# A change to a kernel

A Trainium2 kernel in Tile for eight cores. Each change is traced through the code before it is run; then its result is given, and at the end why.

## The inputs

From the reference program:

~~~python
D_MODEL = 1024
BATCH = 1
SEQ = 1024
DEPTH = 1
SSM_EXPAND = 2
SSM_D_INNER = SSM_EXPAND * D_MODEL
SSM_HEAD_DIM = 64
SSM_HEADS = SSM_D_INNER // SSM_HEAD_DIM
SSM_GROUPS = 8
SSM_STATE = 128
SSM_CONV = 4
SSM_CHUNK = 256
SSM_XBC = SSM_D_INNER + 2 * SSM_GROUPS * SSM_STATE
SC_WIDTH = D_MODEL
SC_CONV = 3
D_IN_PROJ = SSM_D_INNER + SSM_XBC + SSM_HEADS + 4 * SC_WIDTH
SPLIT_Z = SSM_D_INNER
SPLIT_XBC = SPLIT_Z + SSM_XBC
SPLIT_DT = SPLIT_XBC + SSM_HEADS
SPLIT_SCB = SPLIT_DT + SC_WIDTH
SPLIT_SCC = SPLIT_SCB + SC_WIDTH
SPLIT_SCX = SPLIT_SCC + SC_WIDTH
N_BRANCH = 2
DN_ALPHA = (2 * DEPTH) ** 0.25
DN_BETA = (8 * DEPTH) ** -0.25
LN_EPS = 1e-5
RMS_EPS = 1e-5
DT_MIN = 1e-3
DT_MAX = 1e-1
kernel_name = "hybrid_ssd_shortconv_gated_merge"
_drawn_inputs = setup_float32
def setup_float32(seed: int = 0) -> dict:
    key = jax.random.key(0)
    ks = jax.random.split(key, 20)
    f32 = jnp.float32
    nrm = lambda k, shape, sc: jax.random.normal(k, shape, f32) * sc
    u_dt = jax.random.uniform(ks[7], (DEPTH, SSM_HEADS), f32)
    dt0 = jnp.exp(u_dt * (math.log(DT_MAX) - math.log(DT_MIN)) + math.log(DT_MIN))
    dt_bias = dt0 + jnp.log(-jnp.expm1(-dt0))
    return {
        "x": nrm(ks[0], (BATCH, SEQ, D_MODEL), 1.0),
        "c": nrm(ks[1], (BATCH, D_MODEL), 1.0),
        "w_mod": nrm(ks[2], (DEPTH, D_MODEL, 3 * D_MODEL), 0.5 * D_MODEL ** -0.5),
        "b_mod": nrm(ks[3], (DEPTH, 3 * D_MODEL), 0.01),
        "w_in": nrm(ks[4], (DEPTH, D_MODEL, D_IN_PROJ), D_MODEL ** -0.5),
        "conv_ssm_w": nrm(ks[5], (DEPTH, SSM_CONV, SSM_XBC), SSM_CONV ** -0.5),
        "conv_ssm_b": nrm(ks[6], (DEPTH, SSM_XBC), 0.01),
        "dt_bias": dt_bias,
        "a_log": jnp.log(jax.random.uniform(ks[8], (DEPTH, SSM_HEADS), f32, 1.0, 16.0)),
        "d_skip": 1.0 + nrm(ks[9], (DEPTH, SSM_HEADS), 0.1),
        "ssm_norm_w": 1.0 + nrm(ks[10], (DEPTH, SSM_D_INNER), 0.1),
        "conv_sc_w": nrm(ks[11], (DEPTH, SC_CONV, SC_WIDTH), SC_CONV ** -0.5),
        "w_branch_a": nrm(ks[12], (DEPTH, SSM_D_INNER, D_MODEL), DN_BETA * SSM_D_INNER ** -0.5),
        "w_branch_b": nrm(ks[13], (DEPTH, SC_WIDTH, D_MODEL), DN_BETA * SC_WIDTH ** -0.5),
        "w_gate": nrm(ks[14], (DEPTH, D_MODEL, N_BRANCH * D_MODEL), D_MODEL ** -0.5),
        "b_gate": nrm(ks[15], (DEPTH, N_BRANCH * D_MODEL), 0.01),
        "w_out": nrm(ks[16], (DEPTH, D_MODEL, D_MODEL), DN_BETA * D_MODEL ** -0.5),
        "ln_g": 1.0 + nrm(ks[17], (DEPTH, D_MODEL), 0.1),
        "ln_b": nrm(ks[18], (DEPTH, D_MODEL), 0.01),
    }
def setup_float32(seed=0):
    import zlib
    import numpy as np
    out = dict(_drawn_inputs(seed))
    spreads = {}
    factors = {'b_mod': 8.0,
     'conv_ssm_b': 8.0,
     'd_skip': 8.0,
     'ssm_norm_w': 6.386,
     'b_gate': 30.065,
     'ln_b': 5.848}
    for name, (base, spread) in spreads.items():
        noise = np.random.default_rng([zlib.crc32(name.encode()), seed]).standard_normal(out[name].shape)
        drawn = base * np.exp(spread * noise) if base else spread * noise
        out[name] = __import__('jax').numpy.asarray(drawn.astype(out[name].dtype))
    for name, factor in factors.items():
        out[name] = (out[name] * factor).astype(out[name].dtype)
    return out
def setup_inputs():
    return {k: jnp.asarray(v).astype(jnp.bfloat16) for k, v in setup_float32(0).items()}
~~~

## The kernel

This version passes the check below.

~~~python
from concourse import mybir
import concourse.bass as bass
from concourse.libnrt import logical_to_physical_core_id, PhysicalAddress, get_fabric
A = mybir.AluOpType
AF = mybir.ActivationFunctionType
BF = mybir.dt.bfloat16
F32 = mybir.dt.float32
I32 = mybir.dt.int32
AX = mybir.AxisListType
SP = mybir.EngineType.SP
POOL = mybir.EngineType.Pool
ALPHA = 2.0 ** 0.25
ALLC = ("core_a", "core_b", "hbm")
def input_shard_spec():
    return {
        "c": (None, ALLC),
        "w_mod": (None, ALLC, None),
        "dt_bias": (None, ALLC),
        "a_log": (None, ALLC),
        "d_skip": (None, ALLC),
        "ssm_norm_w": (None, ALLC),
        "conv_sc_w": (None, None, ALLC),
    }
def core_address(logical, node):
    return PhysicalAddress.from_phys(
        logical_to_physical_core_id(logical, node, trn_type="TRN2"), node_id=node)
def route_mask(a, b):
    return get_fabric().get_dma_mask(a.rid, int(a.se_id), b.rid, int(b.se_id))
def kernel(tc, ins, outs):
    nc = tc.nc
    groups = [list(range(8))]
    V, S, P, T, SY = nc.vector, nc.scalar, nc.gpsimd, nc.tensor, nc.sync
    def after(a, b, sync=True):
        kind = mybir.DependencyClass.Sync if sync else mybir.DependencyClass.NoSync
        tc.add_manual_dep(a.ins, b.ins.name, mybir.DependencyInfo(kind, mybir.DependencyReason.DATA))
    with tc.sbuf_pool(name="keep", bufs=1) as kp, \
            tc.sbuf_pool(name="work", bufs=2) as wp, \
            tc.psum_pool(name="ps", bufs=1) as pp, \
            tc.manual_schedule(engines={SP}):
        def keep(name, shape, dt=BF):
            return kp.tile(shape, dt, name=name)
        def work(name, shape, dt=BF, bufs=2):
            return wp.tile(shape, dt, name=name, tag=name, bufs=bufs)
        def ps(tag, shape, dt=F32):
            return pp.tile(shape, dt, name="p_" + tag, tag=tag, bufs={"mm": 3, "tr": 2, "cs": 2, "y": 1}[tag])
        modall = keep("modall", [128, 8, 16], F32)
        gatall = keep("gatall", [128, 8, 8], F32)
        ub = keep("ub", [128, 2, 8, 512])
        uT = [ub[:, h] for h in range(2)]
        yrecv = [keep(f"yrecv{h}", [128, 8, 192]) for h in range(2)]
        wa_lo = keep("wa_lo", [128, 8, 1024])
        wa_hi = ub[:].rearrange("p h r f -> p (h r f)").rearrange("p (k n) -> p k n", k=8)
        wo = keep("wo", [128, 8, 1024])
        win = keep("win", [128, 10240])
        fin = [win[:, 4096 * h:4096 * h + 4096].rearrange("p (r f) -> p r f", r=8) for h in range(2)]
        shared = [modall[:], gatall[:]] + uT + [t[:] for t in yrecv]
        with tc.collective(replica_groups=groups, shared_outs=shared, sems=6) as cc:
            def broadcast(slot, out, src, **kw):
                inc = cc.remote_dma_broadcast_einops(out, src, remote_sem=cc.sems[slot], **kw)
                cc.wait_inc(cc.sems[slot], inc, acquire=[out])
            gather_all = dict(repeat="R p f -> S p R f")
            wmod = wo[:, 0:3, :].rearrange("p a b -> p (a b)")
            xo = keep("xo", [128, 1024])
            ccol = keep("ccol", [128, 1])
            S.dma_start(out=wmod[:, 0:1024], in_=ins["w_mod"][0, :, 0:1024])
            S.dma_start(out=ccol[:], in_=ins["c"].rearrange("o p -> p o"))
            S.dma_start(out=wmod[:, 1024:2048], in_=ins["w_mod"][0, :, 1024:2048])
            rows2 = keep("rows2", [45, 128])
            S.dma_start(out=rows2[0:24, :], in_=ins["b_mod"][0].rearrange("(k f) -> k f", f=128))
            S.dma_start(out=rows2[24:40, :], in_=ins["b_gate"][0].rearrange("(k f) -> k f", f=128))
            S.dma_start(out=rows2[40:43, :], in_=ins["conv_sc_w"][0])
            S.dma_start(out=rows2[43:45, :], in_=ins["ssm_norm_w"][0].rearrange("(k f) -> k f", f=128))
            pid = SY.partition_id()
            for h in range(2):
                SY.dma_start(out=xo[64 * h:64 * h + 64, :], in_=ins["x"][0, bass.ds(pid * 64 + 512 * h, 64), :])
            win_d = ins["w_in"][0].rearrange("(k p) n -> p k n", p=128)
            def load_win(off, base, n):
                t = win[:, off:off + 8 * n].rearrange("p (k n) -> p k n", k=8)
                return t, SY.dma_start(out=t, in_=win_d[:, :, bass.ds(pid * n + base, n)])
            w_xs, _ = load_win(0, 2048, 256)
            w_dt = keep("w_dt", [128, 8, 4])
            SY.dma_start(out=w_dt[:], in_=win_d[:, :, bass.ds(pid * 4 + 6144, 4)])
            rows = keep("rows", [20, 128])
            cw, cbi = ins["conv_ssm_w"][0], ins["conv_ssm_b"][0]
            for t in range(2):
                SY.dma_start(out=rows[4 * t:4 * t + 4, :], in_=cw[:, bass.ds(pid * 256 + 128 * t, 128)])
            SY.dma_start(out=rows[8:12, :], in_=cw[:, bass.ds(pid * 128 + 2048, 128)])
            SY.dma_start(out=rows[12:16, :], in_=cw[:, bass.ds(pid * 128 + 3072, 128)])
            SY.dma_start(out=rows[16:18, :], in_=cbi[bass.ds(pid * 256, 256)].rearrange("(k f) -> k f", f=128))
            SY.dma_start(out=rows[18:19, :], in_=cbi[bass.ds(pid * 128 + 2048, 128)].unsqueeze(0))
            SY.dma_start(out=rows[19:20, :], in_=cbi[bass.ds(pid * 128 + 3072, 128)].unsqueeze(0))
            hv = keep("hv", [128, 12])
            for q, nm in enumerate(("dt_bias", "a_log", "d_skip")):
                S.dma_start(out=hv[:, 4 * q:4 * q + 4], in_=ins[nm][0:1, :].broadcast_to([128, 4]))
            ident = keep("ident", [128, 128])
            triu = keep("triu", [128, 128])
            slow = keep("slow", [128, 128])
            ones = keep("ones", [128, 128])
            eps = keep("eps", [128, 1], F32)
            P.memset(ones[:], 1.0)
            def select(dst, src, op, step=1):
                P.affine_select(out=dst, in_=src, pattern=[[step, 128]], compare_op=op, fill=0.0,
                                base=0, channel_multiplier=-step)
            select(ident[:], ones[:], A.is_equal)
            V.memset(eps[:], 1e-5)
            def rsqrt(v, n, iters=2):
                sh = work("rs_sh", [128, 8], I32)
                y = work("rs_y", [128, 8], I32)
                hvv = work("rs_h", [128, 8], F32)
                t = work("rs_t", [128, 8], F32)
                V.tensor_scalar(sh[:, 0:n], v.bitcast(I32), 1, None, op0=A.logical_shift_right)
                V.tensor_scalar(y[:, 0:n], sh[:, 0:n], -1, 0x5F3759DF, op0=A.mult, op1=A.add)
                V.tensor_scalar(hvv[:, 0:n], v, -0.5, None, op0=A.mult)
                yf = y[:, 0:n].bitcast(F32)
                for _ in range(iters):
                    V.tensor_tensor(t[:, 0:n], yf, yf, op=A.mult)
                    V.tensor_tensor(t[:, 0:n], t[:, 0:n], hvv[:, 0:n], op=A.mult)
                    V.scalar_tensor_tensor(yf, t[:, 0:n], 1.5, yf, op0=A.add, op1=A.mult)
                return yf
            p_mod = ps("cs", [128, 24])
            modv = keep("modv", [128, 24], F32)
            for j in range(16):
                T.matmul(p_mod[:, j:j + 1], wmod[:, 128 * j:128 * j + 128], ccol[:], start=True, stop=True)
            modv_i = V.tensor_copy(modv[:, 0:16], p_mod[:, 0:16])
            broadcast(0, modall[:], modv[:, 0:16], **gather_all)
            st = keep("ln_st", [128, 12], F32)
            mv = keep("ln_mv", [128, 2], F32)
            r = keep("ln_r", [128, 1], F32)
            for q in range(2):
                V.bn_stats(st[:, 6 * q:6 * q + 6], xo[:, 512 * q:512 * q + 512])
            V.bn_aggr(mv[:], st[:])
            S.activation(r[:], mv[:, 1:2], AF.Ln, bias=eps[:])
            S.activation(r[:], r[:], AF.Exp, scale=-0.5)
            xn = keep("xn", [128, 1024])
            for q in range(2):
                V.tensor_scalar(xn[:, 512 * q:512 * q + 512], xo[:, 512 * q:512 * q + 512], mv[:, 0:1], r[:],
                                op0=A.subtract, op1=A.mult)
            pt = ps("tr", [128, 8, 128], BF)
            for k in range(8):
                T.transpose(pt[:, k, :], xn[:, 128 * k:128 * k + 128], ident[:])
            p_r2 = ps("tr", [128, 45], BF)
            T.transpose(p_r2[:], rows2[:], ident[0:45, 0:45])
            col2 = keep("col2", [128, 45], F32)
            V.tensor_copy(col2[:], p_r2[:])
            V.tensor_scalar(col2[:, 8:16], col2[:, 8:16], 1.0, None, op0=A.add)
            scw, nrm = col2[:, 40:43], col2[:, 43:45]
            bgb = keep("bgb", [128, 16])
            V.tensor_copy(bgb[:], col2[:, 24:40])
            ss_ = keep("ss_", [128, 16], F32)
            V.tensor_reduce(ss_[:], modall[:].rearrange("p r f -> p f r"), axis=AX.X, op=A.add)
            V.tensor_tensor(ss_[:], ss_[:], col2[:, 0:16], op=A.add)
            usend = keep("usend", [128, 2, 8, 64])
            last_u = None
            for h in range(2):
                for k in range(8):
                    src = pt[:, k, 64 * h:64 * h + 64]
                    if k % 3 != 2:
                        last_u = V.tensor_scalar(usend[:, h, k, :], src, ss_[:, 8 + k:9 + k], ss_[:, k:k + 1],
                                                 op0=A.mult, op1=A.add)
                    else:
                        S.activation(usend[:, h, k, :], src, AF.Identity, scale=ss_[:, 8 + k:9 + k],
                                     bias=ss_[:, k:k + 1])
                broadcast(1 + h, uT[h], usend[:, h].rearrange("p k t -> p (k t)"), **gather_all)
            uv = [u.rearrange("p r (k t) -> p r k t", t=64) for u in uT]
            w_B, ld = load_win(2048, 4096, 128)
            after(ld, modv_i)
            w_C, ld = load_win(3072, 5120, 128)
            after(ld, last_u)
            w_z, _ = load_win(4096, 0, 256)
            w_sc = [load_win(6144 + 1024 * q, 6176 + 1024 * q, 128)[0] for q in range(4)]
            wg = keep("wg", [128, 8, 2048])
            wgd = ins["w_gate"][0].rearrange("(k p) n -> p k n", p=128)
            SY.dma_start(out=wmod[:, 2048:3072], in_=ins["w_mod"][0, :, 2048:3072])
            for q in range(8):
                SY.dma_start(out=wg[:, :, 256 * q:256 * q + 256], in_=wgd[:, :, 256 * q:256 * q + 256])
            wb = keep("wb", [128, 8, 1024])
            wbd = ins["w_branch_b"][0].rearrange("(k p) n -> p k n", p=128)
            for q in range(4):
                SY.dma_start(out=wb[:, 2 * q:2 * q + 2, :], in_=wbd[:, 2 * q:2 * q + 2, :])
            wad = ins["w_branch_a"][0].rearrange("(k p) n -> p k n", p=128)
            for q in range(4):
                SY.dma_start(out=wa_lo[:, 2 * q:2 * q + 2, :], in_=wad[:, 2 * q:2 * q + 2, :])
            for j in range(16, 24):
                T.matmul(p_mod[:, j:j + 1], wmod[:, 128 * j:128 * j + 128], ccol[:], start=True, stop=True)
            V.tensor_copy(modv[:, 16:24], p_mod[:, 16:24])
            wod = ins["w_out"][0].rearrange("(k p) n -> p k n", p=128)
            for q in range(4):
                SY.dma_start(out=wo[:, 2 * q:2 * q + 2, :], in_=wod[:, 2 * q:2 * q + 2, :])
            lng = keep("lng", [128, 512])
            lnb = keep("lnb", [128, 512])
            for c in range(2):
                cs = slice(512 * c, 512 * c + 512)
                SY.dma_start(out=lng[64 * c:64 * c + 64, :], in_=ins["ln_g"][0:1, cs].broadcast_to([64, 512]))
                SY.dma_start(out=lnb[64 * c:64 * c + 64, :], in_=ins["ln_b"][0:1, cs].broadcast_to([64, 512]))
            select(triu[:], ones[:], A.is_ge)
            select(slow[:], ones[:], A.is_gt, -1)
            p_rows = ps("tr", [128, 20], BF)
            T.transpose(p_rows[:], rows[:], ident[0:20, 0:20])
            col = keep("col", [128, 20], F32)
            V.tensor_copy(col[:], p_rows[:])
            cxw = [[col[:, 4 * t + k:4 * t + k + 1] for k in range(4)] for t in range(4)]
            cxb = [col[:, 16 + t:17 + t] for t in range(4)]
            raw = [keep(f"raw{t}", [128, 515]) for t in range(4)]
            act = [keep(f"act{t}", [128, 1024]) for t in range(4)]
            cx = keep("cx", [128, 1026])
            for t in range(4):
                P.memset(raw[t][:, 0:3], 0.0)
            P.memset(cx[:, 0:2], 0.0)
            wx = [w_xs[:, :, 0:128], w_xs[:, :, 128:256], w_B, w_C]
            zg = keep("zg", [128, 8, 256])
            ysend = [keep(f"ysend{h}", [128, 8, 3, 64]) for h in range(2)]
            silu_gate = []
            def silu(out, in_):
                i = S.activation(out, in_, AF.Silu)
                for g in silu_gate:
                    after(i, g, sync=False)
                return i
            def b512(tag="b512", bufs=6):
                return work(tag, [128, 512], bufs=bufs)
            def proj(w, h):
                p = ps("mm", [128, 512])
                for k in range(8):
                    T.matmul(p[:], w[:, k, :], uv[h][:, :, k, :], start=k == 0, stop=k == 7)
                return p
            def conv_x(t, h):
                p = proj(wx[t], h)
                if h:
                    P.tensor_copy(raw[t][:, 0:3], raw[t][:, 512:515])
                S.activation(raw[t][:, 3:515], p[:], AF.Copy)
                acc = b512()
                S.activation(acc[:], p[:], AF.Identity, scale=cxw[t][3], bias=cxb[t])
                pr = b512("pr", 2)
                P.tensor_scalar(pr[:], raw[t][:, 0:512], cxw[t][0], None, op0=A.mult)
                for k in (2, 1):
                    nxt = b512()
                    V.scalar_tensor_tensor(nxt[:], raw[t][:, k:k + 512], cxw[t][k], acc[:],
                                           op0=A.mult, op1=A.add)
                    acc = nxt
                nxt = b512()
                V.tensor_tensor(nxt[:], acc[:], pr[:], op=A.add)
                return nxt
            def proj_z(h):
                for q in range(2):
                    p = ps("mm", [128, 2, 256])
                    for i in range(2):
                        tt = 4 * q + 2 * i
                        for k in range(8):
                            for c in range(2):
                                T.matmul(p[64 * c:64 * c + 64, i, :], uv[h][:, tt + c, k, :], w_z[:, k, :],
                                         start=k == 0, stop=k == 7)
                    j = 4 * h + 2 * q
                    silu(zg[:, j:j + 2, :], p[:])
            def proj_sc(h):
                o = 512 * h
                pc = proj(w_sc[1], h)
                scc = b512()
                S.activation(scc[:], pc[:], AF.Copy)
                px = proj(w_sc[2], h)
                V.tensor_tensor(cx[:, 2 + o:2 + o + 512], px[:], scc[:], op=A.mult)
                pg = proj(w_sc[3], h)
                g1 = b512()
                silu(g1[:], pg[:])
                acc = b512()
                V.tensor_scalar(acc[:], cx[:, o:o + 512], scw[:, 0:1], None, op0=A.mult)
                for k in range(1, 3):
                    nxt = b512()
                    V.scalar_tensor_tensor(nxt[:], cx[:, o + k:o + k + 512], scw[:, k:k + 1], acc[:],
                                           op0=A.mult, op1=A.add)
                    acc = nxt
                gv = b512()
                V.tensor_tensor(gv[:], g1[:], acc[:], op=A.mult)
                pb = proj(w_sc[0], h)
                V.tensor_tensor(ysend[h][:, :, 2, :], pb[:].rearrange("p (s t) -> p s t", t=64),
                                gv[:].rearrange("p (s t) -> p s t", t=64), op=A.mult)
            L = keep("L", [128, 8, 4, 128])
            def decays():
                p = ps("cs", [128, 8, 4])
                for j in range(8):
                    for k in range(8):
                        for c in range(2):
                            T.matmul(p[64 * c:64 * c + 64, j, :], uv[j // 4][:, 2 * (j % 4) + c, k, :], w_dt[:, k, :],
                                     start=k == 0, stop=k == 7)
                hvf = keep("hvf", [128, 12], F32)
                V.tensor_copy(hvf[:], hv[:])
                ea = keep("ea", [128, 4], F32)
                S.activation(ea[:], hvf[:, 4:8], AF.Exp)
                dtv = keep("dtv", [128, 8, 4], F32)
                bc = lambda ap: ap.unsqueeze(1).broadcast_to([128, 8, 4])
                V.tensor_tensor(dtv[:], p[:], bc(hvf[:, 0:4]), op=A.add)
                na = work("na", [128, 8, 4], F32)
                V.scalar_tensor_tensor(na[:], dtv[:], -1.0, dtv[:], op0=A.mult, op1=A.min)
                S.activation(na[:], na[:], AF.Exp)
                S.activation(na[:], na[:], AF.Ln, bias=1.0)
                V.scalar_tensor_tensor(dtv[:], dtv[:], 0.0, na[:], op0=A.max, op1=A.add)
                am = keep("am", [128, 8, 4])
                V.scalar_tensor_tensor(am[:], dtv[:], -1.0, bc(ea[:]), op0=A.mult, op1=A.mult)
                rhs = []
                for j in range(8):
                    rh = work("rh", [128, 4, 128])
                    (V if j < 5 else P).tensor_tensor(
                        rh[:], triu[:].unsqueeze(1).broadcast_to([128, 4, 128]),
                        am[:, j, :].unsqueeze(2).broadcast_to([128, 4, 128]), op=A.mult)
                    pseg = ps("cs", [128, 4, 128])
                    T.matmul(pseg[:], slow[:], rh[:], start=True, stop=True)
                    last = S.activation(L[:, j], pseg[:], AF.Exp)
                    if j == 0:
                        dth = keep("dth", [128, 8, 4])
                        V.tensor_copy(dth[:], dtv[:])
                        dsk = keep("dsk", [128, 4])
                        V.tensor_copy(dsk[:], hvf[:, 8:12])
                        p2 = ps("tr", [128, 3, 8, 4])
                        for q, m in enumerate((triu, ones, slow)):
                            T.matmul(p2[:, q], m[:], am[:], start=True, stop=True)
                        edt = keep("edt", [128, 3, 8, 4], F32)
                        S.activation(edt[:], p2[:], AF.Exp)
                        tob = keep("tob", [128, 8, 4])
                        V.tensor_copy(tob[:], edt[:, 2])
                silu_gate.append(last)
                return dth, dsk, edt, tob
            states = [None]
            def hb(ap, n=64):
                return ap.unsqueeze(2).broadcast_to([128, 4, n])
            def ssd_chunk(j, ybuf, ss, jj):
                cs = slice(128 * j, 128 * j + 128)
                ptr = ps("tr", [128, 3, 128], BF)
                for q, t in enumerate((0, 1, 2)):
                    T.transpose(ptr[:, q, :], act[t][:, cs], ident[:])
                xb = work("xb", [128, 3, 128])
                S.activation(xb[:], ptr[:], AF.Copy)
                x4 = xb[:, 0:2, :].rearrange("p a (b c) -> p (a b) c", c=64)
                xdt = work("xdt", [128, 4, 64])
                V.tensor_tensor(xdt[:], x4, hb(dth[:, j, :]), op=A.mult)
                xw = work("xw", [128, 4, 64])
                P.tensor_tensor(xw[:], xdt[:], hb(tob[:, j, :]), op=A.mult)
                xd = work("xd", [128, 4, 64])
                P.tensor_tensor(xd[:], x4, hb(dsk[:]), op=A.mult)
                pcs = ps("cs", [128, 128])
                T.matmul(pcs[:], act[2][:, cs], act[3][:, cs], start=True, stop=True)
                cbm = work("cbm", [128, 128])
                V.tensor_tensor(cbm[:], pcs[:], triu[:], op=A.mult)
                M = work("M", [128, 4, 128])
                V.tensor_tensor(M[:], L[:, j], cbm[:].unsqueeze(1).broadcast_to([128, 4, 128]), op=A.mult)
                py = ps("y", [128, 2, 4, 64])
                for h in range(4):
                    T.matmul(py[:, 0, h, :], M[:, h, :], xdt[:, h, :], start=True, stop=True)
                y1 = work("y1", [128, 4, 64])
                if j > 0:
                    T.matmul(py[:, 1], act[3][:, cs], states[-1][:], start=True, stop=True)
                    y0 = work("y0", [128, 4, 64])
                    V.tensor_tensor(y0[:], py[:, 1], hb(edt[:, 0, j, :]), op=A.mult)
                    P.tensor_tensor(xd[:], y0[:], xd[:], op=A.add)
                    V.tensor_tensor(y1[:], py[:, 0], xd[:], op=A.add)
                else:
                    V.tensor_tensor(y1[:], py[:, 0], xd[:], op=A.add)
                if j < 7:
                    psn = ps("cs", [128, 4, 64])
                    T.matmul(psn[:], xb[:, 2, :], xw[:], start=True, stop=True)
                    st = work("state", [128, 4, 64], bufs=3)
                    if j > 0:
                        sd = work("sd", [128, 4, 64], F32, bufs=1)
                        P.tensor_tensor(sd[:], states[-1][:], hb(edt[:, 1, j, :]), op=A.mult)
                        V.tensor_tensor(st[:], psn[:], sd[:], op=A.add)
                    else:
                        V.tensor_copy(st[:], psn[:])
                    states.append(st)
                V.tensor_tensor(ybuf[:, jj, :], y1[:].rearrange("p a b -> p (a b)"), zg[:, j, :], op=A.mult)
                sq = work("sq", [128, 256], bufs=1)
                S.activation(sq[:], ybuf[:, jj, :], AF.Square, accum_out=ss[:, jj:jj + 1])
            def ssd(h):
                ybuf = work("ybuf", [128, 4, 256], bufs=1)
                ss = work("ss", [128, 4], F32)
                for jj in range(4):
                    ssd_chunk(4 * h + jj, ybuf, ss, jj)
                ve = work("ss_e", [128, 4], F32)
                V.tensor_scalar(ve[:], ss[:], 1.0 / 256, 1e-5, op0=A.mult, op1=A.add)
                r = rsqrt(ve[:], 4)
                pt = ps("tr", [128, 2, 512], BF)
                for jj in range(4):
                    yn = work("yn", [128, 256])
                    V.tensor_scalar(yn[:], ybuf[:, jj, :], r[:, jj:jj + 1], None, op0=A.mult)
                    for c in range(2):
                        T.transpose(pt[:, c, 128 * jj:128 * jj + 128], yn[:, 128 * c:128 * c + 128], ident[:])
                for c in range(2):
                    S.activation(ysend[h][:, :, c, :], pt[:, c, :].rearrange("p (s t) -> p s t", t=64),
                                 AF.Copy, scale=nrm[:, c:c + 1])
            def exchange(h):
                broadcast(3 + h, yrecv[h][:], ysend[h][:].rearrange("p s c t -> p s (c t)"),
                          rearrange="R P S F -> S P R F")
            order = (0, 1, 2, 3)
            accs = [conv_x(t, 0) for t in order]
            dth, dsk, edt, tob = decays()
            for t in order:
                silu(act[t][:, 0:512], accs[t][:])
            proj_z(0)
            ssd(0)
            for t in order:
                a = conv_x(t, 1)
                silu(act[t][:, 512:1024], a[:])
            proj_z(1)
            ssd(1)
            proj_sc(0)
            exchange(0)
            proj_sc(1)
            for q in range(4):
                SY.dma_start(out=wa_hi[:, 2 * q:2 * q + 2, :], in_=wad[:, 8 + 2 * q:10 + 2 * q, :])
            exchange(1)
            broadcast(5, gatall[:], modv[:, 16:24], **gather_all)
            gat = keep("gat", [128, 8], F32)
            V.tensor_reduce(gat[:], gatall[:].rearrange("p r f -> p f r"), axis=AX.X, op=A.add)
            V.tensor_tensor(gat[:], gat[:], col2[:, 16:24], op=A.add)
            gbc = xn
            for c in range(2):
                pgb = ps("mm", [128, 4, 128])
                for k in range(4):
                    dg = work("dg", [128, 128])
                    V.tensor_scalar(dg[:], ident[:], gat[:, 4 * c + k:4 * c + k + 1], None, op0=A.mult)
                    T.matmul(pgb[:, k, :], ones[:], dg[:], start=True, stop=True)
                S.activation(gbc[:, 512 * c:512 * c + 512], pgb[:].rearrange("p a b -> p (a b)"), AF.Copy,
                             scale=0.5 / ALPHA)
            for k in range(8):
                (V if k < 4 else P).tensor_tensor(wo[:, k, :], wo[:, k, :], gbc[:], op=A.mult)
            pair = keep("pair", [128, 128], F32)
            P.memset(pair[:], 0.0)
            for base in (0, 64, -64):
                P.affine_select(out=pair[:], in_=pair[:], pattern=[[1, 128]], compare_op=A.not_equal,
                                fill=1.0 / 1024, base=base, channel_multiplier=-1)
            th = keep("gth", [128, 16, 128])
            for q in range(4):
                p = ps("mm", [128, 4, 128])
                for m in range(4):
                    cq = 128 * (4 * q + m)
                    for k in range(8):
                        T.matmul(p[:, m, :], wg[:, k, cq:cq + 128], usend[:, :, k, :], start=k == 0, stop=k == 7)
                V.tensor_tensor(p[:], p[:], bgb[:, 4 * q:4 * q + 4].unsqueeze(2).broadcast_to([128, 4, 128]),
                                op=A.add)
                S.activation(th[:, 4 * q:4 * q + 4, :], p[:], AF.Tanh, scale=0.5)
            def merge(h):
                ts = slice(64 * h, 64 * h + 64)
                yr = yrecv[h][:].rearrange("p r (c t) -> p r c t", t=64)
                po = ps("y", [128, 512])
                for c in range(2):
                    T.matmul(po[64 * c:64 * c + 64, :], ident[:, ts], xo[:, 512 * c:512 * c + 512],
                             start=True, stop=False)
                pb = ps("mm", [128, 8, 64])
                for m in range(8):
                    for r in range(8):
                        T.matmul(pb[:, m, :], wb[:, r, 128 * m:128 * m + 128], yr[:, r, 2, :],
                                 start=r == 0, stop=r == 7)
                mb = work("mb", [128, 8, 64])
                V.scalar_tensor_tensor(mb[:], th[:, 8:16, ts], 1.0, pb[:], op0=A.add, op1=A.mult)
                pa = ps("mm", [128, 8, 64])
                for m in range(8):
                    for k in range(16):
                        T.matmul(pa[:, m, :], (wa_lo if k < 8 else wa_hi)[:, k % 8, 128 * m:128 * m + 128], yr[:, k // 2, k % 2, :],
                                 start=k == 0, stop=k == 15)
                ma = work("ma", [128, 8, 64])
                V.scalar_tensor_tensor(ma[:], th[:, 0:8, ts], 1.0, pa[:], op0=A.add, op1=A.mult)
                mx = work("mx", [128, 8, 64])
                V.tensor_tensor(mx[:], ma[:], mb[:], op=A.add)
                for k in range(8):
                    for c in range(2):
                        T.matmul(po[64 * c:64 * c + 64, :], mx[:, k, :], wo[:, k, 512 * c:512 * c + 512],
                                 start=False, stop=k == 7)
                st = work("ost", [128, 2], F32)
                rr = work("o2", [128, 512], bufs=1)
                V.tensor_scalar(rr[:], po[:], 1.0, 0.0, op0=A.mult, op1=A.add, accum_out=st[:, 0:1])
                sq = work("osq", [128, 512], bufs=1)
                S.activation(sq[:], po[:], AF.Square, accum_out=st[:, 1:2])
                pst = ps("cs", [128, 2])
                T.matmul(pst[:], pair[:], st[:], start=True, stop=True)
                ms = work("oms", [128, 2], F32)
                V.tensor_copy(ms[:], pst[:])
                var = work("ovar", [128, 1], F32)
                V.scalar_tensor_tensor(var[:], ms[:, 0:1], ms[:, 0:1], ms[:, 1:2], op0=A.mult, op1=A.subtract)
                V.tensor_scalar(var[:], var[:], -1.0, 1e-5 / ALPHA ** 2, op0=A.mult, op1=A.add)
                r = rsqrt(var[:], 1)
                t2 = work("o3", [128, 512], bufs=1)
                V.tensor_scalar(t2[:], po[:], ms[:, 0:1], r, op0=A.subtract, op1=A.mult)
                V.tensor_tensor(t2[:], t2[:], lng[:], op=A.mult)
                ot = keep(f"ot{h}", [128, 512])
                V.tensor_tensor(ot[:], t2[:], lnb[:], op=A.add)
                return ot
            def store(cg, h, ot):
                recv = cg.sems[h]
                for arm in tc.SwitchCoreId([POOL]):
                    node = arm.node_id_4
                    r = arm.logical % 8
                    base = arm.logical - r
                    root = core_address(base, node)
                    cg.remote_dma(fin[h][:, r, :], ot[:], remote_sem=recv, pid=root.pnc, routing_id=root.rid,
                                  dma_engine_mask=route_mask(arm.pa, root))
                    if r == 0:
                        total = sum(bin(route_mask(core_address(base + q, node), root)).count("1")
                                    for q in range(8))
                        cg.wait_inc(recv, total, acquire=[fin[h]])
                od = outs[0][0].rearrange("(h r t) (c f) -> h c t r f", h=2, r=8, c=2)
                for c in range(2):
                    SY.dma_start(out=od[h, c], in_=fin[h][64 * c:64 * c + 64, :, :])
        with tc.collective(replica_groups=groups, shared_outs=fin, sems=2, stream="gather") as cg:
            for h in range(2):
                store(cg, h, merge(h))
~~~

## The check

Each version is built for the chip and then run in the instruction-level simulator with its race detector on. The run must end, and the outputs must be finite and agree with the reference within bounds. A version can fail by a data race, a semaphore race, a deadlock, NaN or inf, wrong values, a read of memory that it has not written, or a refusal by the build. The simulator fills memory that was never written with NaN and refuses most reads of bytes that still belong to an earlier tile. Tile gives a tile its slot at its first write; tiles of one tag take their slots in the order in which the code first writes them, while other ready work may be reordered; a deadlock over slots is found when the kernel is built.

## Change 1, to the kernel above

~~~diff
--- before.py
+++ after.py
@@ -67,9 +67,6 @@
             S.dma_start(out=wmod[:, 1024:2048], in_=ins["w_mod"][0, :, 1024:2048])
             rows2 = keep("rows2", [45, 128])
             S.dma_start(out=rows2[0:24, :], in_=ins["b_mod"][0].rearrange("(k f) -> k f", f=128))
-            S.dma_start(out=rows2[24:40, :], in_=ins["b_gate"][0].rearrange("(k f) -> k f", f=128))
-            S.dma_start(out=rows2[40:43, :], in_=ins["conv_sc_w"][0])
-            S.dma_start(out=rows2[43:45, :], in_=ins["ssm_norm_w"][0].rearrange("(k f) -> k f", f=128))
             pid = SY.partition_id()
             for h in range(2):
                 SY.dma_start(out=xo[64 * h:64 * h + 64, :], in_=ins["x"][0, bass.ds(pid * 64 + 512 * h, 64), :])
@@ -78,6 +75,9 @@
                 t = win[:, off:off + 8 * n].rearrange("p (k n) -> p k n", k=8)
                 return t, SY.dma_start(out=t, in_=win_d[:, :, bass.ds(pid * n + base, n)])
             w_xs, _ = load_win(0, 2048, 256)
+            SY.dma_start(out=rows2[24:40, :], in_=ins["b_gate"][0].rearrange("(k f) -> k f", f=128))
+            SY.dma_start(out=rows2[40:43, :], in_=ins["conv_sc_w"][0])
+            SY.dma_start(out=rows2[43:45, :], in_=ins["ssm_norm_w"][0].rearrange("(k f) -> k f", f=128))
             w_dt = keep("w_dt", [128, 8, 4])
             SY.dma_start(out=w_dt[:], in_=win_d[:, :, bass.ds(pid * 4 + 6144, 4)])
             rows = keep("rows", [20, 128])
@@ -91,18 +91,17 @@
             SY.dma_start(out=rows[19:20, :], in_=cbi[bass.ds(pid * 128 + 3072, 128)].unsqueeze(0))
             hv = keep("hv", [128, 12])
             for q, nm in enumerate(("dt_bias", "a_log", "d_skip")):
-                S.dma_start(out=hv[:, 4 * q:4 * q + 4], in_=ins[nm][0:1, :].broadcast_to([128, 4]))
+                SY.dma_start(out=hv[:, 4 * q:4 * q + 4], in_=ins[nm][0:1, :].broadcast_to([128, 4]))
+            SY.dma_start(out=wmod[:, 2048:3072], in_=ins["w_mod"][0, :, 2048:3072])
             ident = keep("ident", [128, 128])
             triu = keep("triu", [128, 128])
             slow = keep("slow", [128, 128])
             ones = keep("ones", [128, 128])
-            eps = keep("eps", [128, 1], F32)
             P.memset(ones[:], 1.0)
             def select(dst, src, op, step=1):
                 P.affine_select(out=dst, in_=src, pattern=[[step, 128]], compare_op=op, fill=0.0,
                                 base=0, channel_multiplier=-step)
             select(ident[:], ones[:], A.is_equal)
-            V.memset(eps[:], 1e-5)
             def rsqrt(v, n, iters=2):
                 sh = work("rs_sh", [128, 8], I32)
                 y = work("rs_y", [128, 8], I32)
@@ -125,19 +124,18 @@
             broadcast(0, modall[:], modv[:, 0:16], **gather_all)
             st = keep("ln_st", [128, 12], F32)
             mv = keep("ln_mv", [128, 2], F32)
-            r = keep("ln_r", [128, 1], F32)
             for q in range(2):
                 V.bn_stats(st[:, 6 * q:6 * q + 6], xo[:, 512 * q:512 * q + 512])
             V.bn_aggr(mv[:], st[:])
-            S.activation(r[:], mv[:, 1:2], AF.Ln, bias=eps[:])
-            S.activation(r[:], r[:], AF.Exp, scale=-0.5)
+            V.tensor_scalar(mv[:, 1:2], mv[:, 1:2], 1e-5, None, op0=A.add)
+            r = rsqrt(mv[:, 1:2], 1)
             xn = keep("xn", [128, 1024])
             for q in range(2):
-                V.tensor_scalar(xn[:, 512 * q:512 * q + 512], xo[:, 512 * q:512 * q + 512], mv[:, 0:1], r[:],
+                V.tensor_scalar(xn[:, 512 * q:512 * q + 512], xo[:, 512 * q:512 * q + 512], mv[:, 0:1], r,
                                 op0=A.subtract, op1=A.mult)
-            pt = ps("tr", [128, 8, 128], BF)
+            pts = [ps("tr", [128, 4, 128], BF) for _ in range(2)]
             for k in range(8):
-                T.transpose(pt[:, k, :], xn[:, 128 * k:128 * k + 128], ident[:])
+                T.transpose(pts[k % 2][:, k // 2, :], xn[:, 128 * k:128 * k + 128], ident[:])
             p_r2 = ps("tr", [128, 45], BF)
             T.transpose(p_r2[:], rows2[:], ident[0:45, 0:45])
             col2 = keep("col2", [128, 45], F32)
@@ -150,16 +148,15 @@
             V.tensor_reduce(ss_[:], modall[:].rearrange("p r f -> p f r"), axis=AX.X, op=A.add)
             V.tensor_tensor(ss_[:], ss_[:], col2[:, 0:16], op=A.add)
             usend = keep("usend", [128, 2, 8, 64])
-            last_u = None
+            for k in range(8):
+                src = pts[k % 2][:, k // 2, :].rearrange("p (h t) -> p h t", h=2)
+                if k % 2 == 0:
+                    last_u = V.tensor_scalar(usend[:, :, k, :], src, ss_[:, 8 + k:9 + k], ss_[:, k:k + 1],
+                                             op0=A.mult, op1=A.add)
+                else:
+                    S.activation(usend[:, :, k, :], src, AF.Identity, scale=ss_[:, 8 + k:9 + k],
+                                 bias=ss_[:, k:k + 1])
             for h in range(2):
-                for k in range(8):
-                    src = pt[:, k, 64 * h:64 * h + 64]
-                    if k % 3 != 2:
-                        last_u = V.tensor_scalar(usend[:, h, k, :], src, ss_[:, 8 + k:9 + k], ss_[:, k:k + 1],
-                                                 op0=A.mult, op1=A.add)
-                    else:
-                        S.activation(usend[:, h, k, :], src, AF.Identity, scale=ss_[:, 8 + k:9 + k],
-                                     bias=ss_[:, k:k + 1])
                 broadcast(1 + h, uT[h], usend[:, h].rearrange("p k t -> p (k t)"), **gather_all)
             uv = [u.rearrange("p r (k t) -> p r k t", t=64) for u in uT]
             w_B, ld = load_win(2048, 4096, 128)
@@ -170,7 +167,6 @@
             w_sc = [load_win(6144 + 1024 * q, 6176 + 1024 * q, 128)[0] for q in range(4)]
             wg = keep("wg", [128, 8, 2048])
             wgd = ins["w_gate"][0].rearrange("(k p) n -> p k n", p=128)
-            SY.dma_start(out=wmod[:, 2048:3072], in_=ins["w_mod"][0, :, 2048:3072])
             for q in range(8):
                 SY.dma_start(out=wg[:, :, 256 * q:256 * q + 256], in_=wgd[:, :, 256 * q:256 * q + 256])
             wb = keep("wb", [128, 8, 1024])
@@ -229,16 +225,12 @@
                 S.activation(raw[t][:, 3:515], p[:], AF.Copy)
                 acc = b512()
                 S.activation(acc[:], p[:], AF.Identity, scale=cxw[t][3], bias=cxb[t])
-                pr = b512("pr", 2)
-                P.tensor_scalar(pr[:], raw[t][:, 0:512], cxw[t][0], None, op0=A.mult)
-                for k in (2, 1):
+                for k in (2, 1, 0):
                     nxt = b512()
                     V.scalar_tensor_tensor(nxt[:], raw[t][:, k:k + 512], cxw[t][k], acc[:],
                                            op0=A.mult, op1=A.add)
                     acc = nxt
-                nxt = b512()
-                V.tensor_tensor(nxt[:], acc[:], pr[:], op=A.add)
-                return nxt
+                return acc
             def proj_z(h):
                 for q in range(2):
                     p = ps("mm", [128, 2, 256])
@@ -282,16 +274,12 @@
                                      start=k == 0, stop=k == 7)
                 hvf = keep("hvf", [128, 12], F32)
                 V.tensor_copy(hvf[:], hv[:])
-                ea = keep("ea", [128, 4], F32)
-                S.activation(ea[:], hvf[:, 4:8], AF.Exp)
                 dtv = keep("dtv", [128, 8, 4], F32)
                 bc = lambda ap: ap.unsqueeze(1).broadcast_to([128, 8, 4])
                 V.tensor_tensor(dtv[:], p[:], bc(hvf[:, 0:4]), op=A.add)
-                na = work("na", [128, 8, 4], F32)
-                V.scalar_tensor_tensor(na[:], dtv[:], -1.0, dtv[:], op0=A.mult, op1=A.min)
-                S.activation(na[:], na[:], AF.Exp)
-                S.activation(na[:], na[:], AF.Ln, bias=1.0)
-                V.scalar_tensor_tensor(dtv[:], dtv[:], 0.0, na[:], op0=A.max, op1=A.add)
+                S.activation(dtv[:], dtv[:], AF.Softplus)
+                ea = keep("ea", [128, 4], F32)
+                S.activation(ea[:], hvf[:, 4:8], AF.Exp)
                 am = keep("am", [128, 8, 4])
                 V.scalar_tensor_tensor(am[:], dtv[:], -1.0, bc(ea[:]), op0=A.mult, op1=A.mult)
                 rhs = []
~~~

### Trace

1. The diff in order.
 - Three `rows2` loads move from the `S` queue to the `SY` queue, after `w_xs`. The rows are 24:40, 40:43 and 43:45.
 - The three `hv` loads go to `SY`. The load of `wmod[:, 2048:3072]` moves up to just behind them.
 - `eps` and `ln_r` go. `mv[:, 1:2]` gets 1e-5 added in place, and `rsqrt(mv[:, 1:2], 1)` yields `r`.
 - `pt`, one `tr` tile of [128, 8, 128] BF, becomes `pts`, two `tr` tiles of [128, 4, 128] BF, with k spread by parity.
 - `usend` is written for both halves at once, even k on `V` and odd k on `S`. Both broadcasts follow.
 - In `conv_x`, the `pr` tile and its `P` op go, and the `V` loop runs over (2, 1, 0).
 - In `decays`, the Exp/Ln softplus chain becomes one `AF.Softplus` in place on `dtv`, and `ea` moves after it.

2. `rows2`: is every row still written before `T.transpose(p_r2[:], rows2[:], ident[0:45, 0:45])`? Row ranges 0:24, 24:40, 40:43 and 43:45 cover all 45, and each write precedes the transpose in code. Tile places the waits across queues. SP runs in the order written, and these loads wait on nothing computed.

3. `wmod[:, 2048:3072]`: `wmod` is `wo[:, 0:3, :]` flattened, so these bytes are `wo[:, 2, :]`. Its readers are `for j in range(16, 24)`, column 128·16 = 2048 up to 3072. The overwriting `wo` load stays behind those matmuls in code, so its WAR dependency is kept. The load now stands ahead of the `w_B` load, which waits on `modv_i`, and it needs no computed value itself.

4. `hv`: three ranges 0:4, 4:8 and 8:12, with `V.tensor_copy(hvf[:], hv[:])` reading them later. All 12 columns are written.

5. Removed `eps` and `ln_r`: does any later line read them? The later epsilons are literals (`1e-5`, `1e-5 / ALPHA ** 2`), and `r` in `ssd` and `merge` is assigned locally. No reader remains.

6. The new `rsqrt` use: `v.bitcast(I32)` on a [128, 1] F32 slice keeps 4-byte elements. `rs_sh`, `rs_y`, `rs_h` and `rs_t` are written in 0:1 before being read there. The result `yf` is F32 [128, 1], a legal per-partition scalar for `V.tensor_scalar`. One Newton step from the 0x5F3759DF seed leaves an error near 0.2%, below a bf16 step. `rs_y` has two slots, and its first holder dies with the `xn` writes.

7. `pts`: the pool gives `"tr": 2`, so the tag has two slots of one bank each. With `mm` 3, `cs` 2 and `y` 1 that makes all 8 banks. Each `pts` tile is 4·128·2 = 1024 bytes, padded to a bank. The index `pts[k % 2][:, k // 2, :]` for k = 0 is tile 0 column 0, for k = 3 tile 1 column 1, and for k = 7 tile 1 column 3. The shapes agree with the readers, whose `src` is [128, 2, 64] against `usend[:, :, k, :]` of [128, 2, 64].

8. Slots of `tr`, by first write. The transpose for k = 0 takes slot 0 for `pts[0]`. The transpose for k = 1 takes slot 1 for `pts[1]`. The next `tr` tile in code is `p_r2 = ps("tr", [128, 45], BF)`, first written by `T.transpose(p_r2[:], ...)`. Both slots are held, so that write must wait until one `pts` tile has had its last reader.

9. When does `pts[0]` see its last reader? Its readers are the `V.tensor_scalar` ops for k = 0, 2, 4, 6, with scalars `ss_[:, 8 + k:9 + k]` and `ss_[:, k:k + 1]`. The readers of `pts[1]` are the `S.activation` ops for k = 1, 3, 5, 7, with the same `ss_` columns as scale and bias. Both tiles therefore need the final `ss_`.

10. What does `ss_` need? It is reduced from `modall`, then `V.tensor_tensor(ss_[:], ss_[:], col2[:, 0:16], op=A.add)`. `col2` comes from `V.tensor_copy(col2[:], p_r2[:])`, followed by the +1 on columns 8:16. So `ss_` needs `col2`, `col2` needs `p_r2`, `p_r2` needs a `tr` slot, and that slot needs the `usend` reads, which need `ss_`. The cycle is closed.

11. Could another order escape it? If `p_r2` were written before `pts[1]`, it could take slot 1, be copied out to `col2` and be released. However, tiles of one tag are first written in the order of the code, and both `pts` tiles come first through k = 0 and k = 1. No other `tr` tile can free a slot, since there are only these two. In the old code `pt` was one tile of 8·128·2 = 2048 bytes, exactly one bank, so `p_r2` found slot 1 free. The cycle therefore holds on every schedule.

12. `usend` and `last_u`: the last `V` op is now k = 6, and `after(ld, last_u)` for `w_C` hangs on it. SP is scheduled in order, so everything behind `w_C` waits on it too. That matters only downstream of the cycle. `usend` itself is covered in full: 8 values of k by both halves.

13. `conv_x`: the loop (2, 1, 0) reads `raw[t][:, 0:512]` at k = 0, with columns 0:3 zeroed or copied and 3:515 written by the Copy. Each call makes 1 + 3 = 4 `b512` tiles. The old code made 1 + 2 + 1 = 4 as well, so the demand on six slots is unchanged. The sum gains the fourth tap in the same way, with one bf16 rounding fewer.

14. `AF.Softplus`: the Trainium skill's list of activation functions ends in an ellipsis and does not name it, so its presence in the enum is not settled by the printed lines. Mathematically max(x, 0) + ln(1 + exp(-|x|)) is softplus, and the in-place F32 operand in SBUF is legal for ScalarE. `ea` is still written before `am` reads it. A missing name would be refused at the build, but nothing printed shows that it is missing.

15. Weighing. The moved loads, the `rsqrt` and the conv loop close. The unsettled point is the `Softplus` name. The slot cycle among `pts[0]`, `pts[1]` and `p_r2` is certain: two slots, three tiles, and the third must be read before either of the first two can be released. The forecast is a deadlock over slots of tag `tr`, found when the kernel is built.

Verdict before the run: it deadlocks (chance of passing: 2 in 100).

### Result

The version deadlocked.

~~~text
concourse.bass_interp.DeadlockException: Deadlock detected!
Tile p_tr_205 (needed by I-206, InstMatmult from kernel.py::140) is waiting for a slot of tag 'tr' of pool 'ps' (bufs=2); all of that tag's slots are held by p_tr_195, p_tr_196.
If the tiles on a line above must be live at the same time, raise bufs= for their tag or give some of them another tag.
Core 0, ins I-208, InstTensorCopy from kernel.py::142 deadlocked waiting for instruction I-206, InstMatmult from kernel.py::140 to complete in instruction I-208
Core 0, ins I-209, InstTensorScalarPtr from kernel.py::143 deadlocked waiting for instruction I-208, InstTensorCopy from kernel.py::142 to complete in instruction I-209
Core 0, ins I-211, InstTensorCopy from kernel.py::146 deadlocked waiting for instruction I-208, InstTensorCopy from kernel.py::142 to complete in instruction I-211
Core 0, ins I-214, InstTensorTensor from kernel.py::149 deadlocked waiting for instruction I-208, InstTensorCopy from kernel.py::142 to complete in instruction I-214
Core 0, ins I-214, InstTensorTensor from kernel.py::149 deadlocked waiting for instruction I-209, InstTensorScalarPtr from kernel.py::143 to complete in instruction I-214
Core 0, ins I-216, InstTensorScalarPtr from kernel.py::154 deadlocked waiting for instruction I-214, InstTensorTensor from kernel.py::149 to complete in instruction I-216
Core 0, ins I-217, InstActivation from kernel.py::157 deadlocked waiting for instruction I-214, InstTensorTensor from kernel.py::149 to complete in instruction I-217
Core 0, ins I-218, InstTensorScalarPtr from kernel.py::154 deadlocked waiting for instruction I-214, InstTensorTensor from kernel.py::149 to complete in instruction I-218
Core 0, ins I-218, InstTensorScalarPtr from kernel.py::154 deadlocked waiting for instruction I-216, InstTensorScalarPtr from kernel.py::154 to start in instruction I-218
Core 0, ins I-219, InstActivation from kernels/tile_own_ec392ee
~~~

## Trying a fix

Steps 8 to 11 found it: `p_tr_205` is `p_r2`, written by I-206, and `p_tr_195` and `p_tr_196` are the two `pts` tiles. I-208 makes `col2`, I-214 the final `ss_`, and I-216 and I-217 wait for it. `p_r2` needs a slot outside `tr`; `cs` has one free.

~~~diff
--- before.py
+++ after.py
@@ -137,5 +137,5 @@
             for k in range(8):
                 T.transpose(pts[k % 2][:, k // 2, :], xn[:, 128 * k:128 * k + 128], ident[:])
-            p_r2 = ps("tr", [128, 45], BF)
+            p_r2 = ps("cs", [128, 45], BF)
             T.transpose(p_r2[:], rows2[:], ident[0:45, 0:45])
             col2 = keep("col2", [128, 45], F32)
~~~

`p_mod` holds one `cs` slot; `p_r2` takes the other and frees it once `col2` is copied, before `decays` needs it. The total stays at eight banks, and both `pts` tiles can drain. The deadlock may have hidden a numeric or support fault: `AF.Softplus` is untried in the simulator, and the layer norm's `rsqrt` now has one Newton step. Neither looks likely to break the bounds, so a pass is expected. Chance of passing: 80 in 100.

The patched version passed the check.

The run confirms that the slot cycle is gone and that `AF.Softplus` is accepted, within the check's bounds; the patched version was not run on a chip. The patch cures the fault and keeps the whole change; until `col2` is copied, both `cs` slots are held. The forecast's "`rsqrt` now has one Newton step" is false: the 1 is `n`, and `iters=2` stands, so two steps run.

## Why change 1 failed

The deciding rule stands in the check's text: a tag's tiles share its `bufs` slots, take them at first write, and are first written in code order. A third tile therefore cannot overtake the two whose last readers wait for its contents. In the kernel before the change `pt` was a single tile, 8·128·2 = 2048 bytes, one bank, so `p_r2` had the second slot.

On a chip. The build stops while the instructions are being ordered, so no program exists and nothing reaches a chip.

The trace in hindsight. The forecast of the trace was right, and steps 8 to 11 decided it. One statement in step 6 is false: in `rsqrt(mv[:, 1:2], 1)` the 1 is `n`, the number of columns, and `iters=2` keeps its default, so two Newton steps run, not one, and the error is smaller than the step says; the forecast does not rest on it. Step 14 left open whether `AF.Softplus` exists and is accepted. The patched version keeps that line and passed, so the doubt closes for this check. The `rsqrt` call, with its two Newton steps, likewise stands in the patched version.

To carry over. When a change splits one PSUM tile into several of the same tag, count the tag's slots against the tiles first written before any is released, and check whether the last readers of the held tiles depend on a later tile of that tag.
